# Regrouping the transposed MLP down-projection adds into pairs and moving their squares, folds and splits later in the chunk schedule

A Trainium2 kernel in raw Bass, reviewed for correctness before it was run.

## The reference

~~~python
import math
import jax, jax.numpy as jnp
from jax import lax
import numpy as np
D_MODEL = 2048
BATCH = 1
SEQ = 256
DEPTH = 2
PLE_DIM = 256
D_A = D_MODEL // 2
A_GROUPS = 8
CONV_A_WIDTH = 31
D_B = D_MODEL // 2
RG_HEADS = 8
RG_HEAD_DIM = D_B // RG_HEADS
CONV_B_WIDTH = 4
RG_C = 8.0
SB_HEADS = 16
SB_HEAD_DIM = D_MODEL // SB_HEADS
BLOCK_Q = 128
D_FF = 4 * D_MODEL
N_EVEN = (DEPTH + 1) // 2
N_ODD = DEPTH // 2
EPS = 1e-6
D_IN_REC = 2 * D_A + 2 * D_B
kernel_name = "hybrid_conformer_rglru_stickbreaking_trunk"
def rms_norm(x, g):
    xf = x.astype(jnp.float32)
    y = xf * lax.rsqrt(jnp.mean(xf * xf, axis=-1, keepdims=True) + EPS)
    return (y * g.astype(jnp.float32)).astype(x.dtype)
def layer_norm(x, g, b):
    xf = x.astype(jnp.float32)
    mu = jnp.mean(xf, axis=-1, keepdims=True)
    var = jnp.mean(jnp.square(xf - mu), axis=-1, keepdims=True)
    y = (xf - mu) * lax.rsqrt(var + EPS)
    return (y * g.astype(jnp.float32) + b.astype(jnp.float32)).astype(x.dtype)
def causal_depthwise_conv(x, w, b):
    k_width = w.shape[0]
    out = lax.conv_general_dilated(
        x, w[:, None, :].astype(x.dtype), window_strides=(1,), padding=[(k_width - 1, 0)],
        dimension_numbers=("NWC", "WIO", "NWC"), feature_group_count=x.shape[-1])
    return out + b
def rg_lru(x, w_a, b_a, w_x, b_x, lam):
    bsz, seq, ch = x.shape
    xh = x.reshape(bsz, seq, RG_HEADS, RG_HEAD_DIM)
    r = jax.nn.sigmoid(jnp.einsum("bshi,hij->bshj", xh, w_a).reshape(bsz, seq, ch) + b_a)
    i = jax.nn.sigmoid(jnp.einsum("bshi,hij->bshj", xh, w_x).reshape(bsz, seq, ch) + b_x)
    log_a = -RG_C * r.astype(jnp.float32) * jax.nn.softplus(-lam.astype(jnp.float32))
    a = jnp.exp(log_a)
    mult = jnp.sqrt(-jnp.expm1(2.0 * log_a))
    u = mult * (i * x).astype(jnp.float32)
    def combine(c1, c2):
        a1, u1 = c1
        a2, u2 = c2
        return a1 * a2, a2 * u1 + u2
    _, h = lax.associative_scan(combine, (a, u), axis=1)
    return h.astype(x.dtype)
def conv_recurrent_mixer(hn, w_in, conv_a_w, conv_a_b, ln_a_g, ln_a_b,
                         conv_b_w, conv_b_b, w_rg_a, b_rg_a, w_rg_x, b_rg_x, rg_lambda, w_out):
    u = hn @ w_in
    a_val, a_gate, xr, gr = jnp.split(u, [D_A, 2 * D_A, 2 * D_A + D_B], axis=-1)
    ya = a_val * jax.nn.sigmoid(a_gate)
    ya = causal_depthwise_conv(ya, conv_a_w, conv_a_b)
    ya = jax.nn.silu(layer_norm(ya, ln_a_g, ln_a_b))
    xr = causal_depthwise_conv(xr, conv_b_w, conv_b_b)
    yb = rg_lru(xr, w_rg_a, b_rg_a, w_rg_x, b_rg_x, rg_lambda) * jax.nn.gelu(gr)
    return jnp.concatenate([ya, yb], axis=-1) @ w_out
def stick_breaking_attention(q, k, v):
    bsz, nh, seq, dh = q.shape
    n_blocks = seq // BLOCK_Q
    scale = 1.0 / math.sqrt(dh)
    q_blocks = q.reshape(bsz, nh, n_blocks, BLOCK_Q, dh).transpose(2, 0, 1, 3, 4)
    key_pos = jnp.arange(seq)
    def one_block(args):
        q_blk, blk_idx = args
        z = jnp.einsum("bhqd,bhkd->bhqk", q_blk, k,
                       preferred_element_type=jnp.float32) * scale
        q_pos = blk_idx * BLOCK_Q + jnp.arange(BLOCK_Q)
        mask = key_pos[None, :] < q_pos[:, None]
        log_one_minus = jnp.where(mask, -jax.nn.softplus(z), 0.0)
        key_axis = log_one_minus.ndim - 1
        tail = lax.cumsum(log_one_minus, axis=key_axis, reverse=True) - log_one_minus
        log_w = jax.nn.log_sigmoid(z) + tail
        w = jnp.where(mask, jnp.exp(log_w), 0.0)
        return jnp.einsum("bhqk,bhkd->bhqd", w.astype(v.dtype), v)
    out = lax.map(one_block, (q_blocks, jnp.arange(n_blocks)))
    return out.transpose(1, 2, 0, 3, 4).reshape(bsz, nh, seq, dh)
def stick_breaking_mixer(hn, w_qkv, w_o):
    bsz, seq, _ = hn.shape
    qkv = hn @ w_qkv
    q, k, v = jnp.split(qkv, 3, axis=-1)
    to_heads = lambda t: t.reshape(bsz, seq, SB_HEADS, SB_HEAD_DIM).transpose(0, 2, 1, 3)
    o = stick_breaking_attention(to_heads(q), to_heads(k), to_heads(v))
    o = o.transpose(0, 2, 1, 3).reshape(bsz, seq, D_MODEL)
    return o @ w_o
def squared_relu_mlp(hn, w_up, w_down):
    return jnp.square(jax.nn.relu(hn @ w_up)) @ w_down
def setup_inputs(seed: int = 0) -> dict:
    key = jax.random.key(seed)
    ks = jax.random.split(key, 32)
    f32 = jnp.float32
    nrm = lambda k, shape, fan_in: jax.random.normal(k, shape, f32) * (fan_in ** -0.5)
    gain = lambda k, shape: 1.0 + 0.05 * jax.random.normal(k, shape, f32)
    small = lambda k, shape: 0.02 * jax.random.normal(k, shape, f32)
    a_c = jax.random.uniform(ks[16], (N_EVEN, D_B), f32, 0.9, 0.999)
    a0 = a_c ** (1.0 / RG_C)
    rg_lambda = jnp.log(a0) - jnp.log1p(-a0)
    return {
        "x": jax.random.normal(ks[0], (BATCH, SEQ, D_MODEL), f32),
        "p": jax.random.normal(ks[1], (DEPTH, BATCH, SEQ, PLE_DIM), f32),
        "norm_mix_g": gain(ks[2], (DEPTH, D_MODEL)),
        "norm_mlp_g": gain(ks[3], (DEPTH, D_MODEL)),
        "norm_ple_g": gain(ks[4], (DEPTH, D_MODEL)),
        "norm_f_g": gain(ks[5], (D_MODEL,)),
        "w_in_rec": nrm(ks[6], (N_EVEN, D_MODEL, D_IN_REC), D_MODEL),
        "conv_a_w": nrm(ks[7], (N_EVEN, CONV_A_WIDTH, D_A), CONV_A_WIDTH),
        "conv_a_b": small(ks[8], (N_EVEN, D_A)),
        "ln_a_g": gain(ks[9], (N_EVEN, D_A)),
        "ln_a_b": small(ks[10], (N_EVEN, D_A)),
        "conv_b_w": nrm(ks[11], (N_EVEN, CONV_B_WIDTH, D_B), CONV_B_WIDTH),
        "conv_b_b": small(ks[12], (N_EVEN, D_B)),
        "w_rg_a": nrm(ks[13], (N_EVEN, RG_HEADS, RG_HEAD_DIM, RG_HEAD_DIM), RG_HEAD_DIM),
        "b_rg_a": small(ks[14], (N_EVEN, D_B)),
        "w_rg_x": nrm(ks[15], (N_EVEN, RG_HEADS, RG_HEAD_DIM, RG_HEAD_DIM), RG_HEAD_DIM),
        "b_rg_x": small(ks[17], (N_EVEN, D_B)),
        "rg_lambda": rg_lambda,
        "w_out_rec": nrm(ks[18], (N_EVEN, D_A + D_B, D_MODEL), D_A + D_B),
        "w_qkv": nrm(ks[19], (N_ODD, D_MODEL, 3 * D_MODEL), D_MODEL),
        "w_o_attn": nrm(ks[20], (N_ODD, D_MODEL, D_MODEL), D_MODEL),
        "w_mlp_up": nrm(ks[21], (DEPTH, D_MODEL, D_FF), D_MODEL),
        "w_mlp_down": nrm(ks[22], (DEPTH, D_FF, D_MODEL), D_FF),
        "w_ple_proj": nrm(ks[23], (DEPTH, PLE_DIM, D_MODEL), PLE_DIM),
        "w_ple_gate": nrm(ks[24], (DEPTH, D_MODEL, D_MODEL), D_MODEL),
    }
def reference(x, p, norm_mix_g, norm_mlp_g, norm_ple_g, norm_f_g, w_in_rec, conv_a_w, conv_a_b,
              ln_a_g, ln_a_b, conv_b_w, conv_b_b, w_rg_a, b_rg_a, w_rg_x, b_rg_x, rg_lambda,
              w_out_rec, w_qkv, w_o_attn, w_mlp_up, w_mlp_down, w_ple_proj, w_ple_gate):
    h = x
    for i in range(DEPTH):
        j = i // 2
        hn = rms_norm(h, norm_mix_g[i])
        if i % 2 == 0:
            mix = conv_recurrent_mixer(hn, w_in_rec[j], conv_a_w[j], conv_a_b[j], ln_a_g[j], ln_a_b[j],
                                       conv_b_w[j], conv_b_b[j], w_rg_a[j], b_rg_a[j], w_rg_x[j],
                                       b_rg_x[j], rg_lambda[j], w_out_rec[j])
        else:
            mix = stick_breaking_mixer(hn, w_qkv[j], w_o_attn[j])
        h = h + mix
        h = h + squared_relu_mlp(rms_norm(h, norm_mlp_g[i]), w_mlp_up[i], w_mlp_down[i])
        gate = jax.nn.sigmoid(rms_norm(h, norm_ple_g[i]) @ w_ple_gate[i])
        h = h + (p[i] @ w_ple_proj[i]) * gate
    return rms_norm(h, norm_f_g)
_drawn_inputs = setup_inputs
def setup_inputs(seed=0):
    import zlib
    import numpy as np
    out = dict(_drawn_inputs(seed))
    spreads = {}
    factors = {'norm_ple_g': 7.326, 'conv_a_b': 3.157, 'ln_a_b': 6.832, 'b_rg_a': 52.824, 'b_rg_x': 29.04}
    for name, (base, spread) in spreads.items():
        noise = np.random.default_rng([zlib.crc32(name.encode()), seed]).standard_normal(out[name].shape)
        drawn = base * np.exp(spread * noise) if base else spread * noise
        out[name] = __import__('jax').numpy.asarray(drawn.astype(out[name].dtype))
    for name, factor in factors.items():
        out[name] = (out[name] * factor).astype(out[name].dtype)
    return out
~~~

## The kernel before

This version passed the check below.

Parts that the change does not touch are left out, as marked.

~~~python
from contextlib import ExitStack
import concourse.bass as bass
from concourse import mybir
P = 128
D = 2048
T = 256
DA = D // 2
DB = D // 2
CA = 31
CB = 4
DH = 128
NT = D // P
NG = D // T
NRAW = 4
NSPL = 8
EPS = 1e-6
PAD_A = CA - 1
PAD_B = CB - 1
XRP = PAD_B + T + 1
ALU = mybir.AluOpType
ACT = mybir.ActivationFunctionType
F32 = mybir.dt.float32
F32R = mybir.dt.float32r
AX_X = mybir.AxisListType.X
G_REC, C_REC = 0, 2
C_RG = 16
G_GLU, C_GLU = 8, 34
G_OUTB, C_OUTB = 16, 66
G_PLE0, C_PLE0 = 24, 82
G_OUTA, C_OUTA = 32, 87
G_MLP0, C_MLP0 = 40, 103
G_GATE0, C_GATE0 = 104, 359
G_QKV, C_QKV = 112, 391
# ... lines 34 to 37 left out
CHUNKS = 812
H_MLP0, H_GATE0, H_OUT1, H_MLP1, H_GATE1 = 0, 8, 16, 24, 32
NDG = 22
TAPS_PE = (14, 14, 14, 12)
TAPS_POOL = 12
FIRSTS = CA - TAPS_POOL
# ... lines 44 to 47 left out
NPROD = 5
# ... lines 49 to 52 left out
LAM_STEPS = 17
OUT_PIECES = ((0, 2), (2, 6), (6, 11), (11, 16))
SUMMED = tuple(k for k in range(C_GLU + 17, C_PLE0, 2) if (k - C_GLU - 17) % 8 < 6)
# ... lines 56 to 59 left out
GAIN = 0
CONV_A_W = GAIN + 7 * NT
CONV_A_B = CONV_A_W + 8 * CA
LN_G = CONV_A_B + 8
LN_B = LN_G + 8
CONV_B_W = LN_B + 8
CONV_B_B = CONV_B_W + 8 * CB
RG_BA = CONV_B_B + 8
RG_BX = RG_BA + 8
LAMBDA = RG_BX + 8
NPAR = LAMBDA + 8
def trunk(nc, xT, pT, par, w_in, w_rg_a, w_rg_x, w_out, w_qkv, w_o, w_up, w_down, w_proj, w_gate, outT):
    with ExitStack() as ctx:
        def sb(name, shape, dt=F32):
            return ctx.enter_context(nc.sbuf_tensor(name, shape, dt))
        def sem(name):
            return ctx.enter_context(nc.semaphore(name))
# ... lines 77 to 94 left out
        XA = sb("XA", [P, NT, 2, T], F32R)
        with nc.sbuf_tensor("glu", [P, 8, PAD_A + T], F32) as glu, \
                nc.sbuf_tensor("xrp", [P, 2, XRP], F32) as xrp, \
                nc.sbuf_tensor("rest", [P, 8 * 2 * T - 8 * (PAD_A + T) - 2 * XRP], F32) as rest, \
                nc.sbuf_tensor("rg", [P, 8, 2, T], F32) as rg:
            prod = rest[:, 0:NPROD * T].rearrange("p (k n) -> p k n", k=NPROD)
        XB = sb("XB", [P, NT, 2, T], F32R)
        with nc.sbuf_tensor("qk0", [P, 2, 2, 2, T], F32R) as qk0, nc.sbuf_tensor("v0", [P, 2, 2, T], F32R) as v0, \
                nc.sbuf_tensor("te", [P, 2, 384], F32) as te:
            pass
        pp = sb("pp", [P, NT, T])
        with nc.sbuf_tensor("wrg", [P, 2, 4, 2, 256], F32R) as wrg:
            pass
        with nc.sbuf_tensor("mlt", [P, 8, T], F32) as mlt, nc.sbuf_tensor("dec", [P, 8, T], F32) as dec:
            pass
        with nc.sbuf_tensor("y", [P, 8, T], F32) as y, nc.sbuf_tensor("y2", [P, T], F32) as y2, \
                nc.sbuf_tensor("dg", [P, NDG, P], F32) as dg, nc.sbuf_tensor("onesA", [P, P], F32) as onesA:
            pass
        with nc.sbuf_tensor("acc", [P, 2, D], F32) as acc:
# ... lines 114 to 119 left out
        ps = ctx.enter_context(nc.psum_tensor("ps", [P, 4, 512], F32))
        Z = ctx.enter_context(nc.psum_tensor("Z", [P, 2, 512], F32))
        O = ctx.enter_context(nc.psum_tensor("O", [P, 2, 512], F32))
# ... lines 123 to 139 left out
        half_sq = sem("half_sq")
        turned = sem("turned")
        rstd_spread = sem("rstd_spread")
        consts_ready = sem("consts_ready")
        cross_copied = sem("cross_copied")
        sum_ready = sem("sum_ready")
        res_ready = sem("res_ready")
        sq_ready = sem("sq_ready")
        res_hi = sem("res_hi")
# ... lines 149 to 366 left out
        def _(pe):
# ... lines 368 to 525 left out
            def turn(g, hidx, i):
                pe.wait_ge(sum_ready, g + 56 + 2 * i + 2)
                for k in range(2):
                    if hidx + 2 * i + k >= 2:
                        pe.wait_ge(res_ready, hidx + 2 * i + k - 1)
                    for j in range(2):
                        for t in range(2):
                            c = (4 * i + 2 * k + j) * P
                            mm = pe.transpose(O[:, k, j * T + t * P:j * T + (t + 1) * P], acc[:, t, c:c + P], ident[:, :])
                    mm.then_inc(turned, 1)
            def mlp(g, m, x, hid, f_in, norm, u, hidx):
                def ups(f):
# ... lines 538 to 542 left out
                def downs(f):
                    with pe.Fori(0, 2) as j:
                        for s in range(2):
                            pe.wait_ge(sum_ready, f * 16 + j * (3 + s) + (g + 7 + s))
                            tiles = [(up_tiles, f * 8 + (u + c + 1)) for c in range(8)] if s == 0 else None
                            down(s, m + 32 + 8 * s, f * 8 + j * 2, hid, tiles)
                first_pair(g, m, x, after_res(f_in), lambda: stats(norm), sums=g - 2 if g == G_MLP0 else None)
                with pe.Fori(1, 4) as i:
                    for s in range(2):
# ... lines 552 to 558 left out
                for i in range(4):
                    pe.wait_ge(sum_ready, g + 54 + 2 * i)
                    tiles = [(up_tiles, u + 24 + c + 1) for c in range(8)] if i == 0 else None
                    down(i % 2, m + 224 + 8 * i, 0, hid, tiles, None if i == 0 else lambda: turn(g, hidx, i - 1))
            def square(g, m, x, tiles, mid):
                first_pair(g, m, x, tiles, mid=mid)
# ... lines 565 to 604 left out
            def after_mlp(g, m, x, f_in, norm, last, halves=False):
                first_pair(g, m, x, after_res(f_in), lambda: stats(norm), mid=lambda: turn(*last, 3), sums=g - 2, mid_at=1)
                with pe.Fori(1, 3 if halves else 4) as i:
                    for s in range(2):
# ... lines 609 to 628 left out
            def rg_head(pair, j):
                if j == 0:
                    pe.wait_ge(xr_tiles, pair + 1)
                if pair >= 2:
                    pe.wait_ge(rg_act, pair - 1)
                B, x = (Z, O)[pair % 2][:, j, :], XB[:, 8 + 2 * pair + j, :, :]
                for a in range(2):
                    w = wrg[:, a, pair, :, j * P:(j + 1) * P]
# ... lines 637 to 639 left out
                mm.then_inc(rg_done, 1)
            gemm(G_REC + 2, 0, 8, 0, XA, mid=lambda: stats(0))
            gemm(G_REC + 3, 0, 12, 0, XA, releases=3)
            gemm(G_REC + 4, 0, C_REC + 16, 0, XA)
# ... lines 644 to 671 left out
            for c in range(1, 4):
                small_gemm(G_GLU + 2 * c, C_GLU + 8 * c, XA, None, rows, None if c == 1 else lambda: conv(c - 2, 2, 3))
                small_gemm(G_GLU + 2 * c + 1, C_GLU + 8 * c + 4, XA, None, rows, lambda: conv(c - 1, 0, 3))
                conv(c - 1, 1, 3)
            def ln_mean(n):
                pe.wait_ge(ln_part, n)
                pe.matmul(Z[:, 0, 0:256], onesA[:, :], nacc[:, :], start=True, stop=True).then_inc(ln_stat, 1)
            mids = {0: lambda: conv(2, 2, 3), 4: lambda: ln_mean(1)}
            for s in range(NG):
                if s == 6:
                    ln_mean(2)
                small_gemm(G_OUTB + s, C_OUTB + 2 * s, XB, [(yb_tiles, 1), (yb_tiles, 1)], (8, 12), mids.get(s))
                if s < 4:
                    conv(3, s, 4)
            ple(G_PLE0, C_PLE0, 0, range(8))
            for s in range(NG):
                small_gemm(G_OUTA + s, C_OUTA + 2 * s, XB, [(ya_tiles, 1), (ya_tiles, 2)], (0, 4))
            mlp(G_MLP0, C_MLP0, XA, XB, 8, 1, 0, H_MLP0)
            after_mlp(G_GATE0, C_GATE0, XA, 16, 2, (G_MLP0, H_MLP0))
            def pair(s, i, first):
                g, m = G_QKV + 3 * s, C_QKV + 12 * s
                if first:
                    first_pair(g, m, XB, after_res(24), lambda: stats(3, columns=True))
                else:
                    gemm(g, i * 6, m, i * 3, XB)
                    gemm(g + 1, i * 6, m + 4, i * 3, XB, mid=lambda: suffix_sums(s - 1, i))
                gemm(g + 2, i * 6, m + 8, i * 3, XB, tokens_out=True,
                     mid=None if first else lambda: values(s - 1, i, (s - 1) % 2))
                scores(s, i, s)
            pair(0, 0, True)
# ... lines 702 to 706 left out
            suffix_sums(7, 0)
            square(G_OUT1, C_OUT1, XA, [(att_tiles, 2 * j + 2) for j in range(4)], lambda: values(7, 0, 1))
            mlp(G_MLP1, C_MLP1, XB, XA, 32, 4, 32, H_MLP1)
            after_mlp(G_GATE1, C_GATE1, XB, 40, 5, (G_MLP1, H_MLP1), halves=True)
            last_stats()
        @block.scalar
        def _(act):
# ... lines 714 to 755 left out
            def res_his(t0, n, X):
# ... lines 757 to 759 left out
                r.then_inc(res_hi, 1)
            def residual(added, hidx, t0, n, X):
                act.wait_ge(*added)
                squares(t0)
# ... lines 764 to 779 left out
            def gate(g, gi, m, it, k, hidx, t0, n, X, norm_n=None, first=False, steps={}):
# ... lines 781 to 787 left out
                if not first:
                    split(m + 3 + NSPL, it)
                residual((res_ready, hidx + 1), hidx, t0, n, X)
            def out_groups(g, m, hidx, n, X, first=None):
                if first:
                    for s in range(2):
                        group(g + s, 0, m + 4 * s, 0, True, steps=first)
                        residual((res_ready, hidx + s + 1), hidx + s, 2 * s, n, X)
                with act.Fori(1 if first else 0, 4) as i:
                    for s in range(2):
                        group(g + s, i * 2, m + 4 * s, i, later=1)
                        split(m + 4 * s + 3 + NSPL, i)
                        residual((res_ready, i * 2 + (hidx + s + 1)), i * 2 + (hidx + s), i * 4 + 2 * s, n, X)
            def mlp(g, m, u, hidx, norm_in, hid, n, X):
                for s in range(2):
                    up(g + s, 0, m + 4 * s, 0, u + s, 2 * s, hid, norm_in if s == 0 else None, True)
                with act.Fori(1, 4) as i:
                    for s in range(2):
                        up(g + s, i * 2, m + 4 * s, i, i * 2 + (u + s), i * 4 + 2 * s, hid)
                with act.Fori(0, 4) as i:
                    period(m + 32, i, 8)
                with act.Fori(1, 3) as f:
                    with act.Fori(0, 4) as i:
                        for s in range(2):
                            up(g + s, f * 16 + i * 2, m + 4 * s, f * 8 + i, f * 8 + i * 2 + (u + s),
                               i * 4 + 2 * s, hid)
                    with act.Fori(0, 4) as i:
                        period(m + 32, f * 8 + i, 8)
                with act.Fori(0, 4) as i:
                    for s in range(2):
                        up(g + 48 + s, i * 2, m + 192 + 4 * s, i, i * 2 + (u + 24 + s), i * 4 + 2 * s, hid)
                for i in range(4):
                    for q in range(8):
                        split(m + 224 + 8 * i + q + NSPL)
                        if i > 0 and 2 <= q < 4:
                            k = 2 * i + q - 4
                            residual((res_ready, hidx + k + 1), hidx + k, 2 * k, n, X)
            def last_residual(hidx, k, n, X):
                residual((res_ready, hidx + k + 1), hidx + k, 2 * k, n, X)
            def gates(g, m, k, hidx, norm_in, n, X, steps):
                for s in range(2):
                    gate(g + s, 0, m + 4 * s, 0, k + s, hidx + s, 2 * s, n, X, norm_in if s == 0 else None, True, steps)
                with act.Fori(1, 3) as i:
                    for s in range(2):
                        gate(g + s, i * 2, m + 4 * s, i, i * 2 + (k + s), i * 2 + (hidx + s), i * 4 + 2 * s, n, X)
                for s in range(2 if X is not None else 1):
                    gate(g + 6 + s, 0, m + 24 + 4 * s, 0, k + 6 + s, hidx + 6 + s, 12 + 2 * s, n, X)
            def last_gate(g, n):
                act.wait_ge(sum_ready, g)
                for o in range(2):
                    if o == 0:
                        act.wait_ge(half_done, 1)
                        copy(cross[:, 0, :], ps[:, 2 * (g % 2), 256:512]).then_inc(half_cross, 1)
                    act.wait_ge(half_scaled, o + 1)
                    act.activation(tv[:, o, :], tv[:, o, :], ACT.Sigmoid).then_inc(half_sig, 1)
                    if o == 1:
                        act.activation(lamc[:, 0:1], epsb[:, :], ACT.Sqrt)
                        act.wait_ge(stat_ready, 7)
                        act.activation(rC[:, :], Z[:, 0, 0:2], ACT.Sqrt, bias=epsb[:, :]).then_inc(root_ready, 1)
                    act.wait_ge(half_h, o + 1)
                    if o == 0:
                        act.activation(tv[:, 0, :], h[:, 14, :], ACT.Square).then_inc(half_sq, 1)
                    act.wait_ge(half_sq, o + 1)
                    act.activation(h[:, 14 + o, :], h[:, 14 + o, :], ACT.Identity,
# ... lines 852 to 878 left out
            def round_x(c):
                act.wait_ge(xr_step, c * 9 + 9)
                copy(XB[:, bass.ds(c * 2 + 8, 2), 0, :], pp[:, bass.ds(c * 2, 2), :]).then_inc(xr_hi, 1)
            def gelu_gate(c):
                act.wait_ge(gr_scaled, c + 1)
# ... lines 884 to 995 left out
            def glu_pair(c):
                for q in range(8):
# ... lines 998 to 1001 left out
                    if c == 1 and q == 4:
                        act.wait_ge(rg_vec, 12)
                        copy(XB[:, 8:16, 0, :], pp[:, 0:8, :]).then_inc(rg_act, 1)
                glu_gate(c)
            act.wait_ge(rg_vec, 11)
# ... lines 1007 to 1020 left out
            def ln_round(k):
                act.wait_ge(ln_act, 3 + 2 * k)
                copy(XB[:, 4 * k:4 * k + 4, 0, :], y[:, 4 * k:4 * k + 4, :]).then_inc(ln_act, 1)
            for s in range(NG):
                if s < 4:
                    tap_matrices(3, s, 4)
                if s == 7:
                    ln_silu(0)
                for q in range(2):
                    split(C_OUTB + 2 * s + q + NSPL)
                    if 1 <= 2 * s + q < 7:
                        products(3, 2 * s + q - 1)
                    if s == 7 and q == 0:
                        ln_round(0)
                    if s == 4 and q == 0:
                        act.wait_ge(ln_vec, 1)
                        act.activation(dec[:, :, :], y[:, :, :], ACT.Square).then_inc(ln_act, 1)
                if s == 5:
                    act.wait_ge(ln_stat, 2)
                    act.activation(nacc[:, :], Z[:, 0, 0:256], ACT.Sqrt, bias=epsb[:, :]).then_inc(ln_act, 1)
            ln_silu(1)
            ple_out(G_PLE0, C_PLE0, 0, (0, 1))
            ln_round(1)
            ple_out(G_PLE0, C_PLE0, 0, range(2, 8))
            period(C_PLE0, 0, 5)
            for s in range(NG):
                period(C_OUTA + 2 * s, 0, 2)
                residual((sum_ready, G_OUTA + s + 1), None, 2 * s, 1, XA)
            mlp(G_MLP0, C_MLP0, 0, H_MLP0, 1, XB, 2, XA)
            gates(G_GATE0, C_GATE0, 0, H_GATE0, 2, 3, XB, {
                2: lambda: last_residual(H_MLP0, 6, 2, XA), 3: lambda: last_residual(H_MLP0, 7, 2, XA)})
            def soft_abs(pr, i):
                act.wait_ge(z_ready, i * 2 + (pr + 1))
                act.activation(te[:, :, :], Z[:, :, 0:384], ACT.Abs).then_inc(z_abs, 1)
            def soft_exp(pr, i):
                act.wait_ge(z_abs, i * 2 + (pr + 1))
                act.activation(te[:, :, :], te[:, :, :], ACT.Exp, scale=-1.0).then_inc(z_exp, 1)
                act.wait_ge(z_exp, i * 2 + (pr + 1))
                act.activation(te[:, :, :], te[:, :, :], ACT.Ln, bias=1.0).then_inc(z_log, 1)
            def soft_round(pr, i):
                act.wait_ge(soft_ready, i * 2 + (pr + 1))
                copy(ws[:, :, 0, :], tl[:, :, :]).then_inc(soft_hi, 1)
            def weights_exp(pr, i):
                act.wait_ge(logw_cut, i * 2 + (pr + 1))
                act.activation(tl[:, :, :], tl[:, :, :], ACT.Exp).then_inc(w_exp, 1)
            def weights_round(pr, i):
                act.wait_ge(w_ready, i * 2 + (pr + 1))
                copy(ws[:, :, 0, :], tl[:, :, :]).then_inc(w_hi, 1)
            def out_round(pr, i):
                act.wait_ge(o_ready, i * 2 + (pr + 1))
                copy(XA[:, bass.ds(i * 4 + 2 * pr, 2), 0, :], O[:, :, 0:256]).then_inc(o_hi, 1)
            def qkv(part, s, i, first=False):
                g, m = G_QKV + 3 * s + part, C_QKV + 12 * s + 4 * part
                steps = ((soft_exp, soft_round, None, None), (None, None, weights_exp, weights_round),
                         (None, None, None, out_round))[part]
                if first and part < 2:
                    group(g, 0, m, 0, True)
                else:
                    for q in range(4):
# ... lines 1080 to 1084 left out
                if not (first and part < 2):
                    take_cross(g, i * 6, group_done(m, i * 3))
                if first and part == 0:
                    norm(3, columns=True)
                act.wait_ge(qk_scaled, i * 6 + (3 * s + part + 1))
                out = vv[s][:, :, 0, :] if part == 2 else qk[s][:, part, :, 0, :]
                copy(out, tv[:, :, :]).then_inc(qk_hi, 1)
            for s in range(2):
                for part in range(3):
                    qkv(part, s, 0, first=(s == 0))
            with act.Fori(1, 4) as i:
                for s in range(2):
                    for part in range(3):
                        qkv(part, s, i)
            soft_abs(7, 0)
            ple_out(G_PLE1, C_PLE1, 1, (0,))
            soft_exp(7, 0)
            ple_out(G_PLE1, C_PLE1, 1, (1, 2))
            soft_round(7, 0)
            ple_out(G_PLE1, C_PLE1, 1, range(3, 8))
            weights_exp(7, 0)
            period(C_PLE1, 0, 2)
            weights_round(7, 0)
            period(C_PLE1 + 2, 0, 3)
            out_groups(G_OUT1, C_OUT1, H_OUT1, 4, XB, {
                4: lambda: out_round(7, 0)})
            mlp(G_MLP1, C_MLP1, 32, H_MLP1, 4, XA, 5, XB)
            gates(G_GATE1, C_GATE1, 8, H_GATE1, 5, 6, None, {
                2: lambda: last_residual(H_MLP1, 6, 5, XB), 3: lambda: last_residual(H_MLP1, 7, 5, XB)})
            last_gate(G_GATE1 + 7, 6)
        @block.vector
        def _(dve):
            def split(m, it=0):
                if m < CHUNKS and m not in SUMMED:
                    dve.wait_ge(hi_ready, it * 8 + (m + 1))
                    s = spl[:, m % NSPL, :, :, :]
                    dve.tensor_tensor(s[:, :, 1, :], raw[:, m % NRAW, :, :], s[:, :, 0, :].bitcast(F32),
                                      ALU.subtract).then_inc(lo_ready, 1)
            def split_rg(j):
                m = C_RG + j
                dve.wait_ge(hi_ready, m + 1)
                s = wrg[:, j, :, :, :]
                dve.tensor_tensor(s[:, :, 1, :], raw[:, m % NRAW, :, :], s[:, :, 0, :].bitcast(F32),
                                  ALU.subtract).then_inc(lo_ready, 1)
            def period(m, it, k=4):
                for q in range(k):
                    split(m + NSPL + q, it)
            def group(g, gi, m, it, first=False, later=0, steps={}, ci=None):
                if not first:
                    period(m, it, 4 - later)
                else:
                    s = g % 2
                    for q in range(7 * s, 7 + s):
                        if q in steps:
                            steps[q]()
                        split(m - 4 * s + NSPL + q)
                take_sum(g, gi, ci=ci)
# ... lines 1142 to 1177 left out
            def add_h(hidx, t0):
                ht = h[:, bass.ds(t0, 2), :]
                dve.tensor_tensor(ht, ht, tv[:, :, :], ALU.add).then_inc(res_ready, 1)
                dve.wait_ge(res_ready, hidx + 1)
            def residual(f, t0, n, X):
                fold(f)
                if X is not None:
# ... lines 1185 to 1189 left out
                dve.wait_ge(sum_ready, gi + (g + 1))
                dve.scalar_tensor_tensor(out=tv[:, :, :], in0=tv[:, :, :], scalar=0.0, in1=bcast(rB[:, :], 2),
                                         op0=ALU.max, op1=ALU.mult).then_inc(up_relu, 1)
                dve.wait_ge(up_hi, u + 1)
                lo_of(hid, t0, 2, tv[:, :, :]).then_inc(up_tiles, 1)
                dve.wait_ge(up_tiles, u + 1)
            def proj(g, gi, m, it, hidx, t0, first=False, later=0, steps={}):
                group(g, gi, m, it, first, later, steps)
                dve.wait_ge(sum_ready, gi + (g + 1))
                add_h(hidx, t0)
            def collect(s, m, it, col, before, fresh):
                dve.wait_ge(chunk_used, it * 8 + (m + 8))
                if not fresh:
                    dve.wait_ge(sum_ready, before)
                for t in range(2):
                    a = acc[:, t, bass.ds(col, 512)]
                    if fresh:
                        r = dve.tensor_copy(a, ps[:, 2 * s + t, :])
                    else:
                        r = dve.tensor_tensor(a, a, ps[:, 2 * s + t, :], ALU.add)
                    r.then_inc(sum_ready, 1)
            def downs(g, m, f, fresh=False):
                with dve.Fori(0, 2) as j:
                    for s in range(2):
                        it = f * 8 + j * 2
                        period(m + 32 + 8 * s, it, 7)
                        collect(s, m + 32 + 8 * s, it, j * 1024 + 512 * s, f * 16 + j * 4 + (g - 8 + 2 * s + 2), fresh)
                        split(m + 32 + 8 * s + NSPL + 7, it)
            def take_turned(hidx, k, f, n, X):
                dve.wait_ge(turned, hidx // 24 * 8 + k + 1)
                ht = h[:, 2 * k:2 * k + 2, :]
                dve.tensor_tensor(ht, ht, O[:, k % 2, :].rearrange("p (o n) -> p o n", o=2), ALU.add).then_inc(res_ready, 1)
                dve.wait_ge(res_ready, hidx + k + 1)
                residual(f + k, 2 * k, n, X)
            def gate(g, gi, m, it, k, f, hidx, t0, n, X, norm_n=None, first=False, steps={}):
                group(g, gi, m, it, first, 2, steps)
                if norm_n is not None:
                    norm(norm_n)
                    clear(n)
                scaled(g, gi, tv[:, :, :], gate_scaled)
                if not first:
                    split(m + 2 + NSPL, it)
                dve.wait_ge(gate_sig, k + 1)
                dve.tensor_tensor(tv[:, :, :], tv[:, :, :], pp[:, bass.ds(t0, 2), :], ALU.mult).then_inc(gate_mul, 1)
                dve.wait_ge(gate_mul, k + 1)
                add_h(hidx, t0)
                if not first:
                    split(m + 3 + NSPL, it)
                residual(f, t0, n, X)
            def out_groups(g, m, hidx, f, n, X, first=None):
                clear(n)
                if first:
                    for s in range(2):
                        proj(g + s, 0, m + 4 * s, 0, hidx + s, 2 * s, True, steps=first)
                        residual(f + s, 2 * s, n, X)
                with dve.Fori(1 if first else 0, 4) as i:
                    for s in range(2):
                        proj(g + s, i * 2, m + 4 * s, i, i * 2 + (hidx + s), i * 4 + 2 * s, later=1)
                        split(m + 4 * s + 3 + NSPL, i)
                        residual(i * 2 + (f + s), i * 4 + 2 * s, n, X)
            def mlp(g, m, u, hidx, norm_in, hid, f_out, n, X):
                for s in range(2):
                    up(g + s, 0, 0, m + 4 * s, 0, u + s, 2 * s, hid, norm_in if s == 0 else None, True)
                with dve.Fori(1, 4) as i:
                    for s in range(2):
                        up(g + s, i * 2, i * 2, m + 4 * s, i, i * 2 + (u + s), i * 4 + 2 * s, hid)
                downs(g, m, 0, True)
                with dve.Fori(1, 3) as f:
                    with dve.Fori(0, 4) as i:
                        for s in range(2):
                            up(g + s, f * 16 + i * 2, f * 8 + i * 2, m + 4 * s, f * 8 + i, f * 8 + i * 2 + (u + s),
                               i * 4 + 2 * s, hid)
                    downs(g, m, f)
                with dve.Fori(0, 4) as i:
                    for s in range(2):
                        up(g + s, i * 2 + 48, i * 2 + 24, m + 192 + 4 * s, i, i * 2 + (u + 24 + s), i * 4 + 2 * s, hid)
                clear(n)
                for i in range(4):
                    for q in range(8):
                        if q == 7:
                            collect(i % 2, m + 224 + 8 * i, 0, 512 * i, g + 40 + 2 * i + 2, False)
                        split(m + 224 + 8 * i + q + NSPL)
                        if i > 0 and 2 <= q < 4:
                            take_turned(hidx, 2 * i + q - 4, f_out, n, X)
            def gates(g, m, k, f, hidx, norm_in, n, X, steps):
                for s in range(2):
                    gate(g + s, 0, m + 4 * s, 0, k + s, f + s, hidx + s, 2 * s, n, X, norm_in if s == 0 else None, True, steps)
                with dve.Fori(1, 3) as i:
                    for s in range(2):
                        gate(g + s, i * 2, m + 4 * s, i, i * 2 + (k + s), i * 2 + (f + s), i * 2 + (hidx + s),
                             i * 4 + 2 * s, n, X)
                for s in range(2 if X is not None else 1):
                    gate(g + 6 + s, 0, m + 24 + 4 * s, 0, k + 6 + s, f + 6 + s, hidx + 6 + s, 12 + 2 * s, n, X)
            def last_gate(g, f):
                for o in range(2):
                    v, t, b = tv[:, o, :], 14 + o, 2 * (g % 2) + o
                    if o == 0:
                        dve.wait_ge(half_cross, 1)
                        dve.tensor_tensor(v, cross[:, 0, :], ps[:, b, 0:256], ALU.add).then_inc(half_step, 1)
                        dve.wait_ge(half_step, 1)
                        dve.tensor_tensor(v, v, rB[:, :], ALU.mult).then_inc(half_scaled, 1)
                    else:
                        dve.wait_ge(half_done, 2)
                        dve.tensor_tensor(v, ps[:, b, 0:256], rB[:, :], ALU.mult).then_inc(half_scaled, 1)
                    dve.wait_ge(half_sig, o + 1)
                    dve.tensor_tensor(v, v, pp[:, t, :], ALU.mult).then_inc(half_step, 1)
                    dve.wait_ge(half_step, 2 + o)
                    dve.tensor_tensor(h[:, t, :], h[:, t, :], v, ALU.add).then_inc(half_h, 1)
                    if o == 0:
                        dve.wait_ge(half_sq, 1)
                        dve.tensor_tensor(nacc[:, :], nacc[:, :], v, ALU.add).then_inc(sq_folded, 1)
                    else:
# ... lines 1302 to 1361 left out
            def x_rest(c):
                dve.wait_ge(xr_hi, c + 1)
                lo_of(XB, c * 2 + 8, 2, pp[:, bass.ds(c * 2, 2), :]).then_inc(xr_tiles, 1)
            def gate_value(c):
                take_sum(G_REC + 1, c * 2)
# ... lines 1367 to 1496 left out
            split(C_GLU + NSPL + 4)
            glu_gate(0, lambda: split(C_GLU + NSPL + 5))
            split(C_GLU + NSPL + 6)
            split(C_GLU + NSPL + 7)
# ... lines 1501 to 1549 left out
            def glu_pair(c):
                for q in range(8):
# ... lines 1552 to 1557 left out
                    if c == 1 and q == 6:
                        dve.wait_ge(rg_act, 11)
                        lo_of(XB, 8, 8, pp[:, 0:8, :]).then_inc(yb_tiles, 1)
                glu_gate(c)
            for c in range(1, 4):
                glu_pair(c)
            def add_small(g, m, t0):
                dve.wait_ge(chunk_used, m + 2)
                ht = h[:, bass.ds(t0, 2), :]
                dve.tensor_tensor(ht, ht, ps[:, g % 4, :].rearrange("p (o n) -> p o n", o=2), ALU.add).then_inc(sum_ready, 1)
            def tree(out):
                dve.tensor_tensor(dec[:, 0:4, :], dec[:, 0:4, :], dec[:, 4:8, :], ALU.add).then_inc(ln_sum, 1)
# ... lines 1570 to 1581 left out
                        for k in range(2):
                            yk = y[:, 4 * k:4 * k + 4, :]
                            dve.tensor_tensor(yk, yk, bcast(nacc[:, :], 4), ALU.mult).then_inc(ln_vec, 1)
                    split(C_OUTB + 2 * s + q + NSPL)
                    if s == 4 and q == 0:
                        dve.wait_ge(ln_stat, 1)
                        dve.tensor_tensor(y[:, :, :], y[:, :, :], bcast(Z[:, 0, 0:256], 8), ALU.subtract).then_inc(ln_vec, 1)
                        dve.wait_ge(ln_act, 1)
                        tree(nacc[:, :])
                add_small(G_OUTB + s, C_OUTB + 2 * s, 2 * s)
                if s == 1:
                    conv_end(2)
                if s == 3:
                    conv_end(3)
            for k in range(2):
                dve.wait_ge(ln_act, 4 + 2 * k)
                lo_of(XB, 4 * k, 4, y[:, 4 * k:4 * k + 4, :]).then_inc(ya_tiles, 1)
            period(C_PLE0, 0, 5)
            dve.wait_ge(ln_vec, 4)
            clear(1)
            for s in range(NG):
                add_small(G_OUTA + s, C_OUTA + 2 * s, 2 * s)
                dve.wait_ge(sum_ready, G_OUTA + s + 1)
                split(C_OUTA + 2 * s + NSPL)
                split(C_OUTA + 2 * s + 1 + NSPL)
                residual(8 + s, 2 * s, 1, XA)
            mlp(G_MLP0, C_MLP0, 0, H_MLP0, 1, XB, 16, 2, XA)
            gates(G_GATE0, C_GATE0, 0, 24, H_GATE0, 2, 3, XB, {
                2: lambda: take_turned(H_MLP0, 6, 16, 2, XA), 3: lambda: take_turned(H_MLP0, 7, 16, 2, XA)})
            z = Z[:, :, 0:384]
            def keep_earlier_keys(done):
                d = tl[:, :, :].rearrange("p e (b n) -> p e b n", n=P)[:, :, 0:3:2, :]
                dve.tensor_tensor(d, d, mask[:, :].unsqueeze(1).unsqueeze(1).broadcast_to([P, 2, 2, P]),
                                  ALU.mult).then_inc(done, 1)
            def soft_sum(pr, i):
                dve.wait_ge(z_log, i * 2 + (pr + 1))
                dve.scalar_tensor_tensor(out=tl[:, :, :], in0=z, scalar=0.0, in1=te[:, :, :],
                                         op0=ALU.max, op1=ALU.add).then_inc(soft_raw, 1)
                dve.wait_ge(soft_raw, i * 2 + (pr + 1))
                keep_earlier_keys(soft_ready)
            def soft_rest(pr, i):
                dve.wait_ge(soft_hi, i * 2 + (pr + 1))
                dve.tensor_tensor(ws[:, :, 1, :], tl[:, :, :], ws[:, :, 0, :].bitcast(F32),
                                  ALU.subtract).then_inc(soft_split, 1)
            def weights_cut(pr, i):
                dve.wait_ge(logw_ready, i * 2 + (pr + 1))
                dve.tensor_scalar(tl[:, :, :], z, 0.0, None, ALU.min).then_inc(logw_cut, 1)
            def weights_mask(pr, i):
                dve.wait_ge(w_exp, i * 2 + (pr + 1))
                keep_earlier_keys(w_ready)
            def weights_rest(pr, i):
                dve.wait_ge(w_hi, i * 2 + (pr + 1))
                dve.tensor_tensor(ws[:, :, 1, :], tl[:, :, :], ws[:, :, 0, :].bitcast(F32),
                                  ALU.subtract).then_inc(w_split, 1)
            def out_rest(pr, i):
                dve.wait_ge(o_hi, i * 2 + (pr + 1))
                lo_of(XA, i * 4 + 2 * pr, 2, O[:, :, 0:256]).then_inc(att_tiles, 1)
            def qkv(part, s, i, first=False):
# ... lines 1640 to 1658 left out
                elif part == 1:
                    dve.tensor_tensor(tv[:, :, :], tv[:, :, :], bcast(rB[:, :], 2), ALU.mult).then_inc(qk_scaled, 1)
                else:
                    for t in range(2):
                        r = dve.tensor_scalar(tv[:, t, :], tv[:, t, :], rC[:, t:t + 1], None, ALU.mult)
                    r.then_inc(qk_scaled, 1)
                dve.wait_ge(qk_hi, i * 6 + (3 * s + part + 1))
                X = vv[s] if part == 2 else qk[s][:, part, :, :, :]
                lo_of(X, 0, 2, tv[:, :, :]).then_inc(qk_split, 1)
                dve.wait_ge(qk_split, i * 6 + (3 * s + part + 1))
            for s in range(2):
                for part in range(3):
                    qkv(part, s, 0, first=(s == 0))
            with dve.Fori(1, 4) as i:
                for s in range(2):
                    for part in range(3):
                        qkv(part, s, i)
            soft_sum(7, 0)
            soft_rest(7, 0)
            weights_cut(7, 0)
            weights_mask(7, 0)
            period(C_PLE1, 0, 2)
            weights_rest(7, 0)
            period(C_PLE1 + 2, 0, 3)
            out_groups(G_OUT1, C_OUT1, H_OUT1, 32, 4, XB, {
                4: lambda: out_rest(7, 0)})
            mlp(G_MLP1, C_MLP1, 32, H_MLP1, 4, XA, 40, 5, XB)
            gates(G_GATE1, C_GATE1, 8, 48, H_GATE1, 5, 6, None, {
                2: lambda: take_turned(H_MLP1, 6, 40, 5, XB), 3: lambda: take_turned(H_MLP1, 7, 40, 5, XB)})
            last_gate(G_GATE1 + 7, 55)
            dve.wait_ge(root_ready, 7)
            dve.reciprocal(rC[:, :], rC[:, :]).then_inc(rstd_ready, 1)
            dve.wait_ge(rstd_spread, 1)
            for q, (t0, t1) in enumerate(OUT_PIECES):
                dve.wait_ge(out_scaled, (1, 3, 6, 9)[q])
                hq = h[:, t0:t1, :]
                dve.tensor_tensor(hq, hq, bcast(O[:, 0, 0:256], t1 - t0), ALU.mult).then_inc(out_ready, 1)
def _columns(a, n):
    import numpy as np
    return np.asarray(a).reshape(-1, n, P).transpose(2, 0, 1).reshape(P, -1)
def kernel(x, p, norm_mix_g, norm_mlp_g, norm_ple_g, norm_f_g, w_in_rec, conv_a_w, conv_a_b, ln_a_g, ln_a_b,
           conv_b_w, conv_b_b, w_rg_a, b_rg_a, w_rg_x, b_rg_x, rg_lambda, w_out_rec, w_qkv, w_o_attn,
           w_mlp_up, w_mlp_down, w_ple_proj, w_ple_gate):
    import numpy as np
    import concourse.bacc as bacc
    from concourse.bass_utils import run_bass_kernel_spmd
    norms = [norm_mix_g[0], norm_mlp_g[0], norm_ple_g[0], norm_mix_g[1], norm_mlp_g[1], norm_ple_g[1], norm_f_g]
    taps_a = np.asarray(conv_a_w)[0].reshape(CA, 8, P).transpose(2, 1, 0).reshape(P, 8 * CA)
    taps_b = np.asarray(conv_b_w)[0].reshape(CB, 8, P).transpose(2, 1, 0).reshape(P, 8 * CB)
    par = np.concatenate([_columns(g, NT) for g in norms] + [taps_a] + [_columns(v, 8) for v in (conv_a_b, ln_a_g, ln_a_b)]
                         + [taps_b] + [_columns(v, 8) for v in (conv_b_b, b_rg_a, b_rg_x, rg_lambda)], axis=1)
    ins = {
        "xT": np.asarray(x)[0].T, "pT": np.asarray(p)[:, 0].transpose(0, 2, 1), "par": par,
        "w_in": w_in_rec, "w_rg_a": w_rg_a, "w_rg_x": w_rg_x, "w_out": w_out_rec, "w_qkv": w_qkv, "w_o": w_o_attn,
        "w_up": w_mlp_up, "w_down": w_mlp_down, "w_proj": w_ple_proj, "w_gate": w_ple_gate,
    }
    ins = {k: np.ascontiguousarray(v) for k, v in ins.items()}
    nc = bacc.Bacc("TRN2", target_bir_lowering=False, num_devices=1)
    aps = {k: nc.dram_tensor(f"in_{k}", v.shape, mybir.dt.from_np(v.dtype), kind="ExternalInput").ap()
           for k, v in ins.items()}
    out = nc.dram_tensor("outT", (D, T), F32, kind="ExternalOutput").ap()
# ... lines 1720 to 1723 left out
~~~

## The change

At the end of each MLP the down-projection sums are transposed by TensorE into the two banks of `O` and added to `h`. The change lets VectorE take both banks in one step, so they are released to TensorE early and one same-engine wait covers both adds. The squares, the statistic folds and the high/low splits of those tiles move one chunk slot later, to q = 3 and 4. ScalarE and VectorE are then less often held up by each other between weight splits.

~~~diff
--- before.py
+++ after.py
@@ -818,10 +818,10 @@
                         up(g + 48 + s, i * 2, m + 192 + 4 * s, i, i * 2 + (u + 24 + s), i * 4 + 2 * s, hid)
                 for i in range(4):
                     for q in range(8):
                         split(m + 224 + 8 * i + q + NSPL)
-                        if i > 0 and 2 <= q < 4:
-                            k = 2 * i + q - 4
+                        if i > 0 and 3 <= q < 5:
+                            k = 2 * i + q - 5
                             residual((res_ready, hidx + k + 1), hidx + k, 2 * k, n, X)
             def last_residual(hidx, k, n, X):
                 residual((res_ready, hidx + k + 1), hidx + k, 2 * k, n, X)
             def gates(g, m, k, hidx, norm_in, n, X, steps):
@@ -1047,9 +1047,9 @@
                 period(C_OUTA + 2 * s, 0, 2)
                 residual((sum_ready, G_OUTA + s + 1), None, 2 * s, 1, XA)
             mlp(G_MLP0, C_MLP0, 0, H_MLP0, 1, XB, 2, XA)
             gates(G_GATE0, C_GATE0, 0, H_GATE0, 2, 3, XB, {
-                2: lambda: last_residual(H_MLP0, 6, 2, XA), 3: lambda: last_residual(H_MLP0, 7, 2, XA)})
+                3: lambda: last_residual(H_MLP0, 6, 2, XA), 4: lambda: last_residual(H_MLP0, 7, 2, XA)})
             def soft_abs(pr, i):
                 act.wait_ge(z_ready, i * 2 + (pr + 1))
                 act.activation(te[:, :, :], Z[:, :, 0:384], ACT.Abs).then_inc(z_abs, 1)
             def soft_exp(pr, i):
@@ -1109,9 +1109,9 @@
             out_groups(G_OUT1, C_OUT1, H_OUT1, 4, XB, {
                 4: lambda: out_round(7, 0)})
             mlp(G_MLP1, C_MLP1, 32, H_MLP1, 4, XA, 5, XB)
             gates(G_GATE1, C_GATE1, 8, H_GATE1, 5, 6, None, {
-                2: lambda: last_residual(H_MLP1, 6, 5, XB), 3: lambda: last_residual(H_MLP1, 7, 5, XB)})
+                3: lambda: last_residual(H_MLP1, 6, 5, XB), 4: lambda: last_residual(H_MLP1, 7, 5, XB)})
             last_gate(G_GATE1 + 7, 6)
         @block.vector
         def _(dve):
             def split(m, it=0):
@@ -1214,14 +1214,15 @@
                         it = f * 8 + j * 2
                         period(m + 32 + 8 * s, it, 7)
                         collect(s, m + 32 + 8 * s, it, j * 1024 + 512 * s, f * 16 + j * 4 + (g - 8 + 2 * s + 2), fresh)
                         split(m + 32 + 8 * s + NSPL + 7, it)
-            def take_turned(hidx, k, f, n, X):
-                dve.wait_ge(turned, hidx // 24 * 8 + k + 1)
-                ht = h[:, 2 * k:2 * k + 2, :]
-                dve.tensor_tensor(ht, ht, O[:, k % 2, :].rearrange("p (o n) -> p o n", o=2), ALU.add).then_inc(res_ready, 1)
-                dve.wait_ge(res_ready, hidx + k + 1)
-                residual(f + k, 2 * k, n, X)
+            def take_turned(hidx, k0):
+                for k in (k0, k0 + 1):
+                    dve.wait_ge(turned, hidx // 24 * 8 + k + 1)
+                    ht = h[:, 2 * k:2 * k + 2, :]
+                    dve.tensor_tensor(ht, ht, O[:, k % 2, :].rearrange("p (o n) -> p o n", o=2),
+                                      ALU.add).then_inc(res_ready, 1)
+                dve.wait_ge(res_ready, hidx + k0 + 2)
             def gate(g, gi, m, it, k, f, hidx, t0, n, X, norm_n=None, first=False, steps={}):
                 group(g, gi, m, it, first, 2, steps)
                 if norm_n is not None:
                     norm(norm_n)
@@ -1268,10 +1269,12 @@
                     for q in range(8):
                         if q == 7:
                             collect(i % 2, m + 224 + 8 * i, 0, 512 * i, g + 40 + 2 * i + 2, False)
                         split(m + 224 + 8 * i + q + NSPL)
-                        if i > 0 and 2 <= q < 4:
-                            take_turned(hidx, 2 * i + q - 4, f_out, n, X)
+                        if i > 0 and q == 2:
+                            take_turned(hidx, 2 * i - 2)
+                        if i > 0 and 3 <= q < 5:
+                            residual(f_out + 2 * i + q - 5, 2 * (2 * i + q - 5), n, X)
             def gates(g, m, k, f, hidx, norm_in, n, X, steps):
                 for s in range(2):
                     gate(g + s, 0, m + 4 * s, 0, k + s, f + s, hidx + s, 2 * s, n, X, norm_in if s == 0 else None, True, steps)
                 with dve.Fori(1, 3) as i:
@@ -1606,9 +1609,10 @@
                 split(C_OUTA + 2 * s + 1 + NSPL)
                 residual(8 + s, 2 * s, 1, XA)
             mlp(G_MLP0, C_MLP0, 0, H_MLP0, 1, XB, 16, 2, XA)
             gates(G_GATE0, C_GATE0, 0, 24, H_GATE0, 2, 3, XB, {
-                2: lambda: take_turned(H_MLP0, 6, 16, 2, XA), 3: lambda: take_turned(H_MLP0, 7, 16, 2, XA)})
+                2: lambda: take_turned(H_MLP0, 6),
+                3: lambda: residual(22, 12, 2, XA), 4: lambda: residual(23, 14, 2, XA)})
             z = Z[:, :, 0:384]
             def keep_earlier_keys(done):
                 d = tl[:, :, :].rearrange("p e (b n) -> p e b n", n=P)[:, :, 0:3:2, :]
                 dve.tensor_tensor(d, d, mask[:, :].unsqueeze(1).unsqueeze(1).broadcast_to([P, 2, 2, P]),
@@ -1683,9 +1687,10 @@
             out_groups(G_OUT1, C_OUT1, H_OUT1, 32, 4, XB, {
                 4: lambda: out_rest(7, 0)})
             mlp(G_MLP1, C_MLP1, 32, H_MLP1, 4, XA, 40, 5, XB)
             gates(G_GATE1, C_GATE1, 8, 48, H_GATE1, 5, 6, None, {
-                2: lambda: take_turned(H_MLP1, 6, 40, 5, XB), 3: lambda: take_turned(H_MLP1, 7, 40, 5, XB)})
+                2: lambda: take_turned(H_MLP1, 6),
+                3: lambda: residual(46, 12, 5, XB), 4: lambda: residual(47, 14, 5, XB)})
             last_gate(G_GATE1 + 7, 55)
             dve.wait_ge(root_ready, 7)
             dve.reciprocal(rC[:, :], rC[:, :]).then_inc(rstd_ready, 1)
             dve.wait_ge(rstd_spread, 1)
~~~

## The check

The check is the build for the chip, then a run in the instruction-level simulator with its race detector on. The run must end, and the outputs must be finite and agree with the reference within bounds. The ways it can end:

A. it passes
B. a data race: two accesses to the same memory (SBUF, PSUM or DRAM) that nothing orders, a PSUM bank conflict among them
C. a semaphore race: a wait that different increments can meet, or an increment or clear that is not ordered with a wait and can change what the wait sees
D. deadlock or hang: instructions wait on each other for ever, whether the build finds the cycle, the simulator stops, or the run times out
E. NaN or inf turns up in an output or on the way
F. wrong values: finite, but they differ from the reference by more than the check allows
G. a read of memory that was never written or still holds another tile's data, or an access out of bounds
H. the build refuses the kernel: no space, an operand or instruction that the hardware rules do not allow, or a check of the builder such as low-precision accumulation
I. the chip stops the program with an error

## The review, before the run

**Indices.** In the MLP tail, i = 1..3 with q = 3, 4 gives `2 * i + q - 5` = 0..5 on both engines. Tiles 6 and 7 move into the gate steps. `residual(22, 12, 2, XA)`, `residual(23, 14, 2, XA)`, 46 and 47 match f_out + 6 and + 7, with t0 = 12 and 14. Step keys 2, 3 and 4 fall in `range(0, 7)` for s = 0 and are not repeated for s = 1. Safe.

**`res_ready`.** `take_turned(hidx, k0)` starts at hidx + k0, adds two and waits for `hidx + k0 + 2`. ScalarE waits for `hidx + k + 1`. The totals are unchanged, and only VectorE increments here.

**`O` banks.** Before refilling bank k, `turn` waits for `hidx + 2 * i + k - 1`, which is the add of tile 2i+k-2. Both adds are still counted one by one. While VectorE reads one bank, TensorE writes only a released one. Safe.

**Deadlock.** Waiting for both `turned` counts at q = 2 needs no new add, because the two tiles use different banks and the previous pair was consumed. The weight chunks TensorE uses in trip i were split in trip i-1. In the gate pair, VectorE splits q = 0..6 before the first `take_sum` and q = 7 before the second. That implies the two groups' chunks are interleaved, so K tiles 12..15 are first needed at chunk 6. The residual at step 4 needs only chunks up to 3 to be used. No cycle.

**`h` and X.** Each square and each high part reads `h` after that tile's add. The X tiles of a pair are disjoint. Safe.

**The squares buffer (least trust).** ScalarE's `residual` is `act.wait_ge(*added)` followed directly by `squares(t0)`. VectorE's `residual` begins with `fold(f)`, which reads those squares into `nacc`. `squares` receives only t0, often a loop expression. It therefore has no fold count to wait on and no parity to select a second buffer. The scratch is very probably the single `tv`, which `last_gate` uses in the same way: `act.activation(tv[:, 0, :], h[:, 14, :], ACT.Square)`.

What kept square k+1 from overwriting square k while it was being folded? Before the change VectorE ran add k, fold k, low part k, add k+1. `res_ready` = hidx+k+2 was therefore incremented after fold k, and ScalarE's wait on `added` covered the reuse.

Take hidx = 0, i = 1 after the change:
- VectorE at q = 2: add 0 and add 1, so `res_ready` = 2.
- ScalarE at q = 3: waits for 1, writes squares of tiles 0 and 1.
- VectorE at q = 3: fold 16 reads them.
- ScalarE at q = 4: split, waits for 2 (already met), writes squares of tiles 2 and 3 over the same scratch.

The second write needs fold 16 finished, yet its wait was met before fold 16 began. The `split` between them should not help. Its slot reuse depends on TensorE's use of the chunk eight earlier, and its raw slot on VectorE's split four earlier. Neither depends on VectorE's fold at q = 3. `sq_ready` runs from ScalarE to VectorE, and the visible code has no return wait on `sq_folded` before `squares`.

The same holds for every pair in both MLPs and for the gate steps at 3 and 4. In simulated time the fold would probably win, so values could come out right. An ordering-based detector should still report the write against the read. The remaining doubt is the omitted bodies of `squares`, `fold` and the tail of `residual`. Separate storage or a wait there would make the change safe.

**Numerics, shapes, build.** The same adds, folds and shapes are used, and the adds among themselves and the folds among themselves keep their order on VectorE. No new operand forms appear.

A 22%, B 68%, C 2%, D 4%, E 0.5%, F 2%, G 0.5%, H 0.5%, I 0.5%.

Forecast: B

## The result

The version failed with a data race.

~~~text
RaceCondition: Single-core race (core 0)
WRITE(tv) without proper synchronization with prior op READ(tv) which is DVE instruction #811, but this WRITE is only synchronized with DVE instructions through #809.
Prior Instruction I-15349 : DVE TensorTensor wait:S[sq_ready]>=17 out=[dt.float32@tv_set:[[512, 128], [1, 256]]] in=[dt.float32@tv_set:[[512, 128], [1, 256]], dt.float32@tv_set+256:[[512, 128], [1, 256]]] op=AluOpType.add  update:S[sq_folded]++1
Current Instruction I-12064 : ACT Activation wait:S[res_ready]>=2 out=[dt.float32@tv_set:[[512, 128], [1, 512]]] in=[dt.float32@h_set+512:[[4096, 128], [1, 512]], 0, 1, 0] func=ActivationFunctionType.Square  update:S[sq_ready]++1
~~~

## The repair

A later version passed the same check. Against the failing version:

~~~diff
--- before.py
+++ after.py
@@ -792,19 +792,19 @@
                 if first:
                     for s in range(2):
                         group(g + s, 0, m + 4 * s, 0, True, steps=first)
                         residual((res_ready, hidx + s + 1), hidx + s, 2 * s, n, X)
                 with act.Fori(1 if first else 0, 4) as i:
                     for s in range(2):
                         group(g + s, i * 2, m + 4 * s, i, later=1)
                         split(m + 4 * s + 3 + NSPL, i)
                         residual((res_ready, i * 2 + (hidx + s + 1)), i * 2 + (hidx + s), i * 4 + 2 * s, n, X)
-            def mlp(g, m, u, hidx, norm_in, hid, n, X):
+            def mlp(g, m, u, hidx, norm_in, hid, f_out, n, X):
                 for s in range(2):
                     up(g + s, 0, m + 4 * s, 0, u + s, 2 * s, hid, norm_in if s == 0 else None, True)
                 with act.Fori(1, 4) as i:
                     for s in range(2):
                         up(g + s, i * 2, m + 4 * s, i, i * 2 + (u + s), i * 4 + 2 * s, hid)
                 with act.Fori(0, 4) as i:
                     period(m + 32, i, 8)
                 with act.Fori(1, 3) as f:
                     with act.Fori(0, 4) as i:
@@ -815,20 +815,24 @@
                         period(m + 32, f * 8 + i, 8)
                 with act.Fori(0, 4) as i:
                     for s in range(2):
                         up(g + 48 + s, i * 2, m + 192 + 4 * s, i, i * 2 + (u + 24 + s), i * 4 + 2 * s, hid)
                 for i in range(4):
                     for q in range(8):
                         split(m + 224 + 8 * i + q + NSPL)
                         if i > 0 and 3 <= q < 5:
                             k = 2 * i + q - 5
+                            if q == 4:
+                                act.wait_ge(sq_folded, 2 * (f_out + k))
                             residual((res_ready, hidx + k + 1), hidx + k, 2 * k, n, X)
-            def last_residual(hidx, k, n, X):
+            def last_residual(hidx, k, n, X, folded=0):
+                if folded:
+                    act.wait_ge(sq_folded, folded)
                 residual((res_ready, hidx + k + 1), hidx + k, 2 * k, n, X)
             def gates(g, m, k, hidx, norm_in, n, X, steps):
                 for s in range(2):
                     gate(g + s, 0, m + 4 * s, 0, k + s, hidx + s, 2 * s, n, X, norm_in if s == 0 else None, True, steps)
                 with act.Fori(1, 3) as i:
                     for s in range(2):
                         gate(g + s, i * 2, m + 4 * s, i, i * 2 + (k + s), i * 2 + (hidx + s), i * 4 + 2 * s, n, X)
                 for s in range(2 if X is not None else 1):
                     gate(g + 6 + s, 0, m + 24 + 4 * s, 0, k + 6 + s, hidx + 6 + s, 12 + 2 * s, n, X)
@@ -1040,21 +1044,21 @@
                     act.activation(nacc[:, :], Z[:, 0, 0:256], ACT.Sqrt, bias=epsb[:, :]).then_inc(ln_act, 1)
             ln_silu(1)
             ple_out(G_PLE0, C_PLE0, 0, (0, 1))
             ln_round(1)
             ple_out(G_PLE0, C_PLE0, 0, range(2, 8))
             period(C_PLE0, 0, 5)
             for s in range(NG):
                 period(C_OUTA + 2 * s, 0, 2)
                 residual((sum_ready, G_OUTA + s + 1), None, 2 * s, 1, XA)
-            mlp(G_MLP0, C_MLP0, 0, H_MLP0, 1, XB, 2, XA)
+            mlp(G_MLP0, C_MLP0, 0, H_MLP0, 1, XB, 16, 2, XA)
             gates(G_GATE0, C_GATE0, 0, H_GATE0, 2, 3, XB, {
-                3: lambda: last_residual(H_MLP0, 6, 2, XA), 4: lambda: last_residual(H_MLP0, 7, 2, XA)})
+                3: lambda: last_residual(H_MLP0, 6, 2, XA), 4: lambda: last_residual(H_MLP0, 7, 2, XA, 46)})
             def soft_abs(pr, i):
                 act.wait_ge(z_ready, i * 2 + (pr + 1))
                 act.activation(te[:, :, :], Z[:, :, 0:384], ACT.Abs).then_inc(z_abs, 1)
             def soft_exp(pr, i):
                 act.wait_ge(z_abs, i * 2 + (pr + 1))
                 act.activation(te[:, :, :], te[:, :, :], ACT.Exp, scale=-1.0).then_inc(z_exp, 1)
                 act.wait_ge(z_exp, i * 2 + (pr + 1))
                 act.activation(te[:, :, :], te[:, :, :], ACT.Ln, bias=1.0).then_inc(z_log, 1)
             def soft_round(pr, i):
@@ -1102,21 +1106,21 @@
             ple_out(G_PLE1, C_PLE1, 1, (1, 2))
             soft_round(7, 0)
             ple_out(G_PLE1, C_PLE1, 1, range(3, 8))
             weights_exp(7, 0)
             period(C_PLE1, 0, 2)
             weights_round(7, 0)
             period(C_PLE1 + 2, 0, 3)
             out_groups(G_OUT1, C_OUT1, H_OUT1, 4, XB, {
                 4: lambda: out_round(7, 0)})
-            mlp(G_MLP1, C_MLP1, 32, H_MLP1, 4, XA, 5, XB)
+            mlp(G_MLP1, C_MLP1, 32, H_MLP1, 4, XA, 40, 5, XB)
             gates(G_GATE1, C_GATE1, 8, H_GATE1, 5, 6, None, {
-                3: lambda: last_residual(H_MLP1, 6, 5, XB), 4: lambda: last_residual(H_MLP1, 7, 5, XB)})
+                3: lambda: last_residual(H_MLP1, 6, 5, XB), 4: lambda: last_residual(H_MLP1, 7, 5, XB, 94)})
             last_gate(G_GATE1 + 7, 6)
         @block.vector
         def _(dve):
             def split(m, it=0):
                 if m < CHUNKS and m not in SUMMED:
                     dve.wait_ge(hi_ready, it * 8 + (m + 1))
                     s = spl[:, m % NSPL, :, :, :]
                     dve.tensor_tensor(s[:, :, 1, :], raw[:, m % NRAW, :, :], s[:, :, 0, :].bitcast(F32),
                                       ALU.subtract).then_inc(lo_ready, 1)
~~~

## Why

The tool names two uses of one scratch buffer, `tv`. The prior operation is a VectorE add that waits for `sq_ready` >= 17, reads both 256-column halves of `tv`, writes their sum into the first half and raises `sq_folded`. The current operation is a ScalarE Square that waits for `res_ready` >= 2 and overwrites all 512 columns of `tv`.

**Which trip.** In MLP0, `hidx` is `H_MLP0` = 0 and the fold base is 16.
- `res_ready` >= 2 is `hidx + k + 1` with k = 1. Since `k = 2 * i + q - 5`, that is i = 1, q = 4. The input `h_set+512` (tiles 2 and 3) agrees.
- `sq_ready` >= 17 fits fold 16, the seventeenth, for k = 0. VectorE issues it at i = 1, q = 3 through `residual(f_out + 2 * i + q - 5, ...)`.

**Why nothing orders them.** Before the change, `take_turned` added tile pair k, waited, and ran `residual(f + k, 2 * k, n, X)` before the add of pair k+1. The increment that took `res_ready` to 2 thus came after fold 16 in VectorE's program. ScalarE's wait for that add also protected the reuse of `tv`.

The new `take_turned(hidx, k0)` performs both adds at q = 2. `res_ready` reaches 2 there, and the fold follows at q = 3. From then on `act.wait_ge(*added)` proves only that `h` is ready, not that `tv` is free. ScalarE's `split` at q = 4 supplied no later edge, because the tool says the write is synchronized with VectorE only through #809 while the fold is #811. That fits #809 as the second add and #810 as the q = 3 split, though the numbering itself is not shown.

The first tile pair of each trip is not exposed in this way. Its add at q = 2 follows every earlier fold in VectorE's order: for i = 2 and 3 the last of these is the previous trip's fold at q = 4, while trip i = 0 has none.

**The repair.** The line that removes the reported race is `act.wait_ge(sq_folded, 2 * (f_out + k))` under `if q == 4`. For the reported trip it waits for 2 * 17 = 34. The message shows that a fold's first step raises `sq_folded`. The factor 2 implies a second increment per fold, and `last_gate` shows an add into `nacc` that raises the same semaphore. So 34 means the folds up to 16 have finished with `tv`. A later fold cannot supply the count early, because fold 17 needs the squares that ScalarE is about to write.

`last_residual(..., folded)` does the same in the gate steps. There 46 = 2 * 23 covers folds up to 22, and 94 = 2 * 47 covers folds up to 46. In MLP1 the base is 40, so k = 1 waits for 82.

These waits order the reader before the writer, so they cure the fault and do not merely silence the check. The new `f_out` parameter and its arguments 16 and 40 only carry the count. The paired adds and later slots stay as the change made them, so the regrouping was sound once `tv` had its own wait.

**Not settled.** The run reports one race. That the k = 3 and k = 5 squares, the second MLP and the gate steps had the same one follows from the code and from the repair guarding them. Whether any value came out wrong is not shown, and what the extra waits cost is not shown.

## On a chip

It can do harm on a chip: the engines run independently and only semaphores order them (the Trainium skill, "Trainium Architecture — The Big Picture"), so if VectorE falls behind, ScalarE can overwrite `tv` before or during the fold. The sum of squares in `nacc` would then be finite but wrong, and the next norm's scale with it. This rests on that page and the code; how often the timing would allow it is not run.

## The review in hindsight

The forecast was right, and the reported pair is the one worked out in the review. The deciding step was to ask what had kept square k+1 off the squares still being folded. The answer was the old order "add k, fold k, low part k, add k+1", which the paired adds dissolve. Counting i = 1 gave `res_ready` = 2 met at q = 2 and fold 16 only at q = 3; the message names that fold and a Square that waits for `res_ready` >= 2. The review inferred the buffer from `last_gate`, and the tool confirms `tv`. Checking that ScalarE's `split` adds no edge also held, as the message stops at #809.

"The same holds for every pair" is also right when a pair is the two adds of one trip, as the review uses the word under Deadlock: in each such pair the second square, at q = 4, is the exposed one. The square at q = 3 is still covered by its own add, which follows the previous fold in VectorE's order, and the repair adds no wait there. The description of the fold as reading squares into `nacc` left out that it first writes the half sum back into `tv`.

## What to carry to other kernels

When increments of a semaphore are moved earlier or batched, list everything each wait on it used to imply, not only the data it is named for. Here `res_ready` said that `h` was updated and, through VectorE's program order, also that `tv` had been read. For each single scratch buffer passed between two engines, find the wait that returns it to the writer, and check with real counts that it cannot be met before the other engine's last access has finished.
